# A change to a kernel

A Trainium2 kernel in raw Bass. Each change is traced through the code before it is run; then its result is given, and at the end why.

## The inputs

From the reference program:

~~~python
D_MODEL = 1024
BATCH = 1
SEQ = 512
DEPTH = 4
N_MIXERS = 3
N_ATTN_LAYERS = (DEPTH + 2) // 3
N_CONV_LAYERS = (DEPTH + 1) // 3
N_POOL_LAYERS = DEPTH // 3
N_HEADS = 8
HEAD_DIM = D_MODEL // N_HEADS // 2
ROT_DIM = HEAD_DIM // 4
ROPE_THETA = 500000.0
Q_BLOCK = 128
LAMBDA_STD = 0.1
CONV_WIDTH = 31
POOL_WINDOWS = (2, 4, 8, 16)
N_POOL_GROUPS = len(POOL_WINDOWS)
POOL_GROUP = D_MODEL // N_POOL_GROUPS
D_FF = int(math.ceil(8 * D_MODEL / 3 / 256) * 256)
ALPHA = float((2 * DEPTH) ** 0.25)
BETA = float((8 * DEPTH) ** -0.25)
LN_EPS = 1e-5
kernel_name = 'hybrid_diffattn_conformer_pool_deepnorm'
_drawn_inputs = setup_inputs
def setup_inputs(seed: int = 0) -> dict:
    key = jax.random.key(seed)
    ks = jax.random.split(key, 24)
    D = D_MODEL
    f32 = jnp.float32
    nrm = lambda k, shape, s: jax.random.normal(k, shape, f32) * s
    return {
        'x': nrm(ks[0], (BATCH, SEQ, D), 1.0),
        'attn_wqkv': nrm(ks[1], (N_ATTN_LAYERS, D, 3 * D), D ** -0.5),
        'attn_wo': nrm(ks[2], (N_ATTN_LAYERS, D, D), BETA * D ** -0.5),
        'attn_lambda': nrm(ks[3], (N_ATTN_LAYERS, 4, HEAD_DIM), LAMBDA_STD),
        'attn_subln_g': 1.0 + nrm(ks[4], (N_ATTN_LAYERS, 2 * HEAD_DIM), 0.02),
        'conv_pw1_w': nrm(ks[5], (N_CONV_LAYERS, D, 2 * D), D ** -0.5),
        'conv_pw1_b': nrm(ks[6], (N_CONV_LAYERS, 2 * D), 0.02),
        'conv_dw_w': nrm(ks[7], (N_CONV_LAYERS, CONV_WIDTH, D), CONV_WIDTH ** -0.5),
        'conv_dw_b': nrm(ks[8], (N_CONV_LAYERS, D), 0.02),
        'conv_ln_g': 1.0 + nrm(ks[9], (N_CONV_LAYERS, D), 0.02),
        'conv_ln_b': nrm(ks[10], (N_CONV_LAYERS, D), 0.02),
        'conv_pw2_w': nrm(ks[11], (N_CONV_LAYERS, D, D), BETA * D ** -0.5),
        'conv_pw2_b': nrm(ks[12], (N_CONV_LAYERS, D), 0.02),
        'pool_w': nrm(ks[13], (N_POOL_LAYERS, N_POOL_GROUPS, POOL_GROUP, POOL_GROUP), BETA * POOL_GROUP ** -0.5),
        'pool_b': nrm(ks[14], (N_POOL_LAYERS, D), 0.02),
        'pool_scale': 1.0 + nrm(ks[15], (N_POOL_LAYERS, D), 0.1),
        'ffn_w13': nrm(ks[16], (DEPTH, D, 2 * D_FF), D ** -0.5),
        'ffn_w2': nrm(ks[17], (DEPTH, D_FF, D), BETA * D_FF ** -0.5),
        'ln1_g': 1.0 + nrm(ks[18], (DEPTH, D), 0.02),
        'ln1_b': nrm(ks[19], (DEPTH, D), 0.02),
        'ln2_g': 1.0 + nrm(ks[20], (DEPTH, D), 0.02),
        'ln2_b': nrm(ks[21], (DEPTH, D), 0.02),
    }
def setup_inputs(seed=0):
    import zlib
    import numpy as np
    out = dict(_drawn_inputs(seed))
    spreads = {}
    factors = {'attn_lambda': 5.94,
     'attn_subln_g': 22.256,
     'conv_pw1_b': 8.0,
     'conv_dw_b': 8.0,
     'conv_ln_g': 24.937,
     'conv_ln_b': 23.495,
     'conv_pw2_b': 4.548,
     'pool_b': 4.57,
     'pool_scale': 3.584}
    for name, (base, spread) in spreads.items():
        noise = np.random.default_rng([zlib.crc32(name.encode()), seed]).standard_normal(out[name].shape)
        drawn = base * np.exp(spread * noise) if base else spread * noise
        out[name] = __import__('jax').numpy.asarray(drawn.astype(out[name].dtype))
    for name, factor in factors.items():
        out[name] = (out[name] * factor).astype(out[name].dtype)
    return out
~~~

## The kernel

This version passes the check below. Parts that the changes do not touch are left out, as marked.

~~~python
import math
from contextlib import ExitStack
import numpy as np
import concourse.bass as bass
from concourse import mybir
D, SEQ, DEPTH = 1024, 512, 4
P = 128
KD = D // P
TB = SEQ // P
BANK = 512
HEADS, HD = 8, 64
ROT = HD // 4
# ... lines 13 to 16 left out
FC = DFF // P
# ... lines 18 to 76 left out
    for before in range(u - RING, -1, -1):
# ... lines 78 to 80 left out
def form_order():
    order = []
    for p in range(SEVENS):
        if p == 0:
            order += [(p, f) for f in ("A11", "A12", "S2", "S1", "S3")]
        else:
            order += [(p, "A11"), (p - 1, "A22"), (p - 1, "S4"), (p, "A12"), (p, "S2"), (p, "S1"), (p, "S3")]
# ... lines 88 to 90 left out
G_A1, G_S1, G_S23, G_A22, G_S4 = range(5)
FORM_GROUP = {"A11": G_A1, "A12": G_A1, "S1": G_S1, "S2": G_S23, "S3": G_S23, "A22": G_A22, "S4": G_S4}
FORM_PLACE = {"A11": (0, 0), "A12": (0, 1), "S2": (1, 0), "S3": (1, 1), "A22": (2, 0), "S4": (2, 1), "S1": (3, 0)}
T3, T1, T2, T4 = range(4)
# ... lines 95 to 118 left out
def build(nc, x, wqkv, wo, lam, pw1, cln_g, cln_b, pw2, pw2_b, pool_w, pool_b, pool_s, w13, w2, g1, b1, g2, b2,
# ... lines 120 to 194 left out
    t_raw = hid[:, (FC - 8) * SEQ:FC * SEQ].rearrange("p (f k n) -> p f k n", f=4, k=4)
# ... lines 196 to 238 left out
    t_raw_done, t_sum_done, t_hi_done, t_lo_done = sem("t_raw_done"), sem("t_sum_done"), sem("t_hi_done"), sem("t_lo_done")
# ... lines 240 to 242 left out
    u2_done, u3_done, c22_done, c21_done, c12_done = (sem("u2_done"), sem("u3_done"), sem("c22_done"), sem("c21_done"),
                                                       sem("c12_done"))
# ... lines 245 to 287 left out
    def _(sp):
# ... lines 289 to 317 left out
        def load_up(i):
            u0 = unit0[i, "up"]
            for c in range(FC):
                for h in range(2):
                    u = u0 + 2 * c + h
                    src = by_columns(w13[i], h * DFF + c * P)
                    if SEVEN_FROM <= c - 2 < SEVEN_TO:
                        p = SEVENS * i + c - 2 - SEVEN_FROM
                        sp.wait_ge(form_lo[G_S4], p + 1)
                        sp.wait_ge(form_lo[G_S1], p + 1)
# ... lines 328 to 330 left out
        def load_down(i):
            u0 = unit0[i, "down"]
            sp.wait_ge(form_lo[G_S4], SEVENS * (i + 1) - 1)
            sp.wait_ge(form_lo[G_S1], SEVENS * (i + 1) - 1)
# ... lines 335 to 337 left out
            sp.wait_ge(form_lo[G_S1], SEVENS * (i + 1))
# ... lines 339 to 355 left out
        for i in range(DEPTH):
# ... lines 357 to 363 left out
            elif mixer == "convolution":
# ... lines 365 to 377 left out
    def _(pool):
# ... lines 379 to 386 left out
        for i in range(DEPTH):
            mixer = MIXER[i % 3]
            for half, (g, b) in enumerate(((g1, b1), (g2, b2))):
# ... lines 390 to 404 left out
                if half == 1:
                    pool.wait_ge(xT_hi_done, turned_before(n + 1))
                    pool.wait_ge(xT_lo_done, turned_before(n + 1))
                    for p in range(SEVENS):
# ... lines 409 to 414 left out
                        if m:
                            pool.wait_ge(form_lo[G_S23], m)
# ... lines 417 to 462 left out
    def _(act):
        def split_w(u, i=None, scale=RING):
            r = u % RING
            step = 0 if i is None else i * scale
            turns = 0 if i is None else i * (16 * (scale // RING))
            act.wait_ge(raw_loaded[r], turns + loaded(u))
            if slot_user_before(u) is not None:
                act.wait_ge(w_used, step + (slot_user_before(u) + 1))
            nc.scalar.activation(weight_hi(u), raw[:, r, :], ACT.Copy).then_inc(w_hi_done, 1)
        def split_a(src, slot):
            nc.scalar.activation(a_hi[:, slot, :], src, ACT.Copy).then_inc(a_hi_done, 1)
        def transposed(b, s):
            t = order_of(b - 1)[s]
            act.wait_ge(xT_ready, TB * b + s + 1)
            src = ps[:, 2 * t:2 * t + 2, :].rearrange("p b (k n) -> p (b k) n", n=P)
            if to_pooling(b):
                nc.scalar.activation(pT[:, :, t * P:(t + 1) * P], src, ACT.Copy).then_inc(pT_done, 1)
            else:
                nc.scalar.activation(xT_hi[:, :, t * P:(t + 1) * P], src, ACT.Copy).then_inc(xT_hi_done, 1)
        def up(i, stage, n, func, bias, beside=None):
            u0, g0, bank = unit0[i, stage], gated_before(i, stage), up_bank(i, stage)
            which = 0 if stage == "up" else 1
            last_done = (lambda: None)
            def pair(c, it=None):
                for k in range(1 if c == 0 else 0, 2):
                    split_w(u0 + 2 * c + LEAD + k, it)
                if beside and c:
                    beside(c - 1)
                step = 0 if it is None else it * RING
                act.wait_ge(w_used, step + (u0 + 2 * c + which + 1))
                if g0 + c >= 2:
                    act.wait_ge(gated, (0 if it is None else it * 2) + (g0 + c - 1))
                kind = dict(bias=bias(c)) if bias else {}
                nc.scalar.activation(gate[:, c % 2, :], ps[:, bank + 2 * (c % 2) + which, :], func, **kind).then_inc(gate_done, 1)
            def activated(c):
                act.wait_ge(w_used, u0 + 2 * c + which + 1)
                if g0 + c >= 2:
                    act.wait_ge(gated, g0 + c - 1)
                nc.scalar.activation(gate[:, c % 2, :], ps[:, bank + 2 * (c % 2) + which, :], func).then_inc(gate_done, 1)
            def turned_hi(r):
                act.wait_ge(t_sum_done, 4 * i + r + 1)
                nc.scalar.activation(t_hi[:, (T3, T1, T2, T4)[r], :, :], t_raw[:, (T3, T1, T2, T4)[r], :, :], ACT.Copy).then_inc(t_hi_done, 1)
            def form_high(p, g):
                m, (ug, uu) = SEVENS * i + p, seven_units(i, p)
                top, low = raw[:, ug % RING, :], raw[:, uu % RING, :]
                if g == G_A1:
                    act.wait_ge(raw_loaded[ug % RING], loaded(ug))
                    free, src, to = "A12", top, w_hi[:, seven_slot(i, 0), :]
                elif g == G_S1:
                    act.wait_ge(form_sum, 4 * m + 1)
                    free, src, to = "S1", low[:, 0:BANK], form(w_hi, i, "S1")
                elif g == G_S23:
                    act.wait_ge(form_sum, 4 * m + 3)
                    free, src, to = "S3", s23[:, :, :].rearrange("p h n -> p (h n)"), w_hi[:, seven_slot(i, 1), :]
                elif g == G_A22:
                    act.wait_ge(raw_loaded[uu % RING], loaded(uu))
                    free, src, to = "A22", low[:, BANK:2 * BANK], form(w_hi, i, "A22")
                else:
                    act.wait_ge(form_sum, 4 * m + 4)
                    free, src, to = "S4", top[:, BANK:2 * BANK], form(w_hi, i, "S4")
                if p:
                    act.wait_ge(form_used, used(i, p - 1, free))
                else:
                    act.wait_ge(w_used, u0 + 2 * SEVEN_FROM - RING + {"A12": 1, "S3": 2, "A22": 3, "S4": 3, "S1": 4}[free])
                nc.scalar.activation(to, src, ACT.Copy).then_inc(form_hi[g], 1)
            def keep_first(p):
                act.wait_ge(form_used, used(i, p, "A11"))
                if p == 0:
                    act.wait_ge(w_used, u0 + 2 * SEVEN_FROM)
                if p > 1:
                    act.wait_ge(c21_done, SEVENS * i + p - 1)
                nc.scalar.activation(sums_kept(i)[0][:, p % 2, :], ps[:, seven_bank(i), 0:HALF], ACT.Copy).then_inc(kept, 1)
            def first_tokens(p):
                c = SEVEN_FROM + p
                act.wait_ge(form_used, used(i, p, "A12"))
                act.wait_ge(gated, g0 + c - 1)
                nc.scalar.activation(gate[:, c % 2, 0:HALF], ps[:, seven_bank(i), 0:HALF], func).then_inc(head_done, 1)
            def last_tokens(p):
                c = SEVEN_FROM + p
                act.wait_ge(c12_done, SEVENS * i + p + 1)
                nc.scalar.activation(gate[:, c % 2, HALF:SEQ], gate[:, c % 2, HALF:SEQ], func).then_inc(gate_done, 1)
            if bias is None:
# ... lines 545 to 558 stand in the diff
                    form_high(p, G_S1)
                    form_high(p, G_S23)
                    keep_first(p)
                    form_high(p, G_A22)
                    form_high(p, G_S4)
                    last_tokens(p - 1)
                    first_tokens(p)
                after, last = u0 + 2 * SEVEN_TO, SEVENS - 1
                act.wait_ge(form_used, used(i, last, "A12"))
                split_w(after)
                act.wait_ge(form_used, used(i, last, "S1"))
                act.wait_ge(gated, g0 + 1)
                split_a(hid[:, 0:SEQ], 0)
                act.wait_ge(form_used, used(i, last, "S3"))
                split_w(after + 1)
                act.wait_ge(gated, g0 + 2)
                split_a(hid[:, SEQ:2 * SEQ], 1)
                last_tokens(last)
                act.wait_ge(form_used, used(i, last, "S4"))
                act.wait_ge(gated, g0 + n)
            else:
                for c in range(n):
                    pair(c)
        def down(i, stage, n, base, arrived):
            u0 = unit0[i, stage]
            def chunk(c, it=None):
                arrived(c, it)
                if c >= RING:
                    act.wait_ge(w_used, (0 if it is None else it * RING) + (u0 + c - RING + 1))
                src = hid[:, base + c * SEQ:base + (c + 1) * SEQ] if it is None else \
                    hid[:, bass.ds(it * (RING * SEQ) + (base + c * SEQ), SEQ)]
                split_a(src, c % RING)
            body = n - TAIL - LEAD
            for c in range(body % RING):
                split_w(u0 + c + LEAD)
                chunk(c + LEAD)
            k = body % RING
            if body >= RING:
                with act.Fori(0, body // RING) as it:
                    for c in range(k, k + RING):
                        split_w(u0 + c + LEAD, it)
                        chunk(c + LEAD, it)
            for c in range(body, body + TAIL):
                split_w(u0 + c + LEAD)
                chunk(c + LEAD)
        def blocks(i, half):
            b = 2 * i + half + 1
            def squares(s):
                t = order_of(b - 1)[s]
                act.wait_ge(mean_ready, TB * (b - 1) + s + 1)
                nc.scalar.activation(ps[:, 2 * t:2 * t + 2, :], x_nat[:, t, :].rearrange("p (b n) -> p b n", b=2), ACT.Square,
                                     bias=neg_mean[:, s % 2:s % 2 + 1], accum_out=sq_sum[:, s % 2:s % 2 + 1]).then_inc(sq_done, 1)
            if b == 2 * DEPTH:
                for s in range(TB):
                    squares(s)
                return
            if to_pooling(b):
                act.wait_ge(a_lo_done, chunks_before(i, "down") + FC)
            elif half or MIXER[i % 3] != "pooling":
                for k in range(AHEAD):
                    split_w(next_unit(i, half) + k)
            squares(0)
            for s in range(TB):
                if s < TB - 1:
                    squares(s + 1)
                if s == TB - 1 and to_pooling(b):
                    for k in range(AHEAD):
                        split_w(next_unit(i, half) + k)
                elif s == TB - 1:
                    split_w(next_unit(i, half) + AHEAD)
                transposed(b, s)
        transposed(0, 0)
        split_w(0)
        transposed(0, 1)
        for k in range(1, AHEAD + 1):
            split_w(k)
        transposed(0, 2)
        transposed(0, 3)
        heads = 0
        for i in range(DEPTH):
# ... lines 639 to 744 left out
            elif mixer == "convolution":
# ... lines 746 to 784 left out
    def _(dve):
# ... lines 786 to 816 left out
        def normalise(i, half, s, last_unit, onward):
# ... lines 818 to 822 left out
            elif mixer == "pooling":
# ... lines 824 to 922 left out
        for i in range(DEPTH):
# ... lines 924 to 1040 left out
            elif mixer == "convolution":
# ... lines 1042 to 1069 left out
                x_at, y_at = 0, 0
                for c in range(KD):
                    for k in range(1 if c == 0 else 0, 2):
                        split_w(u0 + 2 * c + LEAD + k)
                    if c == 1:
                        dve.wait_ge(gated, g0 + 1)
                        for m in range(ALONE):
                            tap(0, m)
                        x_at = ALONE
                    if c == KD - 1:
                        glued(c)
                    if c >= 2:
                        dve.wait_ge(gated, g0 + c)
                        for m in range(PACE):
                            tap(1, y_at + m)
                            tap(0, x_at + m)
                        x_at, y_at = x_at + PACE, y_at + PACE
                    if c < KD - 1:
                        glued(c)
                dve.wait_ge(gated, g0 + KD)
                while y_at < totals[1]:
                    tap(1, y_at)
                    y_at += 1
                    if x_at < totals[0]:
                        tap(0, x_at)
                        x_at += 1
                def centred(s, t):
                    dve.wait_ge(conv_ready, s + 1)
                    for h in range(2):
                        st = nc.vector.bn_stats(stats[:, s % 2, h, :], ps[:, 2 * t + h, :])
                    link(st)
                    link(nc.vector.bn_aggr(mean_var[:, s % 2, :], stats[:, s % 2, :, :].rearrange("p h n -> p (h n)")))
                    nc.vector.tensor_scalar(var_eps[:, s % 2:s % 2 + 1], mean_var[:, s % 2, 1:2], EPS, None, ALU.add).then_inc(cvar_done, 1)
                    if s == 0:
                        dve.wait_ge(mix_loaded, 48)
                    nc.vector.scalar_tensor_tensor(z_nat(t), ps[:, 2 * t:2 * t + 2, :].rearrange("p b n -> p (b n)"),
                                                   mean_var[:, s % 2, 0:1], cln_g_rows, ALU.subtract, ALU.mult).then_inc(ccentred, 1)
                def scaled(s, t):
                    dve.wait_ge(crstd_done, s + 1)
                    dve.wait_ge(ccentred, s + 1)
                    nc.vector.scalar_tensor_tensor(z_nat(t), z_nat(t), rstd[:, s % 2:s % 2 + 1], cln_b_rows,
                                                   ALU.mult, ALU.add).then_inc(cnormed, 1)
                def back_lo(s, t):
                    dve.wait_ge(chi_done, s + 1)
                    src = ps[:, 2 * t:2 * t + 2, :].rearrange("p b (k n) -> p (b k) n", n=P)
                    at = slice(t * P, (t + 1) * P)
                    nc.vector.tensor_tensor(xT_lo[:, :, at], src, xT_hi[:, :, at].bitcast(f32), ALU.subtract).then_inc(clo_done, 1)
                w0 = unit0[i, "pw2"]
                for s, t in enumerate(ORDER):
                    centred(s, t)
                    scaled(s, t)
                    if s:
                        back_lo(s - 1, ORDER[s - 1])
                    if s == 1:
                        for c in range(LEAD, RING):
                            split_w(w0 + c)
                back_lo(TB - 1, ORDER[TB - 1])
                for c in range(RING, KD):
                    split_w(w0 + c)
                blocks(i, 0, unit0[i, "pw2"] + KD - 1)
            else:
                blocks(i, 0, None)
            u0, g0 = unit0[i, "up"], gated_before(i, "up")
            bank = up_bank(i, "up")
            def pair(c, it=None):
                for k in range(1 if c == 0 else 0, 2):
                    split_w(u0 + 2 * c + LEAD + k, it)
                dve.wait_ge(gate_done, (0 if it is None else it * 2) + (g0 + c + 1))
                dve.wait_ge(w_used, (0 if it is None else it * RING) + (u0 + 2 * c + 2))
                dst = hid[:, c * SEQ:(c + 1) * SEQ] if it is None else hid[:, bass.ds(it * (2 * SEQ) + c * SEQ, SEQ)]
                nc.vector.tensor_tensor(dst, gate[:, c % 2, :], ps[:, bank + 2 * (c % 2) + 1, :], ALU.mult).then_inc(gated, 1)
            def gating(c):
                dve.wait_ge(gate_done, g0 + c + 1)
                dve.wait_ge(w_used, u0 + 2 * c + 2)
                nc.vector.tensor_tensor(hid[:, c * SEQ:(c + 1) * SEQ], gate[:, c % 2, :], ps[:, bank + 2 * (c % 2) + 1, :], ALU.mult).then_inc(gated, 1)
            def tokens_whole():
                turns = turned_before(2 * i + 2)
                dve.wait_ge(xT_hi_done, turns)
                dve.wait_ge(xT_lo_done, turns)
                for r, (k0, at) in enumerate(((4, HALF), (0, HALF), (0, 0), (4, 0))):
# ... lines 1150 to 1162 stand in the diff
            def turned_lo(r):
                dve.wait_ge(t_hi_done, 4 * i + r + 1)
                nc.vector.tensor_tensor(t_lo[:, LOW_PLACE[r], :, :], t_raw[:, r, :, :], t_hi[:, r, :, :].bitcast(f32), ALU.subtract).then_inc(t_lo_done, 1)
            def form_low(p, g):
                m, (ug, uu) = SEVENS * i + p, seven_units(i, p)
                top, low = raw[:, ug % RING, :], raw[:, uu % RING, :]
                dve.wait_ge(form_hi[g], m + 1)
                if g == G_A1:
                    src, hi, to = top, w_hi[:, seven_slot(i, 0), :], w_lo[:, seven_slot(i, 0), :]
                elif g == G_S23:
                    src, hi, to = s23[:, :, :].rearrange("p h n -> p (h n)"), w_hi[:, seven_slot(i, 1), :], w_lo[:, seven_slot(i, 1), :]
                else:
                    f = {G_S1: "S1", G_A22: "A22", G_S4: "S4"}[g]
                    src = {G_S1: low[:, 0:BANK], G_A22: low[:, BANK:2 * BANK], G_S4: top[:, BANK:2 * BANK]}[g]
                    hi, to = form(w_hi, i, f), form(w_lo, i, f)
                nc.vector.tensor_tensor(to, src, hi.bitcast(f32), ALU.subtract).then_inc(form_lo[g], 1)
            X, Y, Z = seven_bank(i), seven_bank(i) + 1, seven_bank(i) + 2
            firsts, (u2, u3) = sums_kept(i)[0], (sums_kept(i)[1][:, h, :] for h in range(2))
            def make_u2(p):
                dve.wait_ge(kept, SEVENS * i + p + 1)
                dve.wait_ge(form_used, used(i, p, "S2"))
                nc.vector.tensor_tensor(u2, firsts[:, p % 2, :], ps[:, Y, 0:HALF], ALU.add).then_inc(u2_done, 1)
            def make_u3_c22(p):
                c = SEVEN_FROM + p
                dve.wait_ge(form_used, used(i, p, "S3"))
                nc.vector.tensor_tensor(u3, firsts[:, p % 2, :], ps[:, Y, 0:HALF], ALU.add).then_inc(u3_done, 1)
                dve.wait_ge(u3_done, SEVENS * i + p + 1)
                nc.vector.tensor_tensor(hid[:, c * SEQ + HALF:(c + 1) * SEQ], u3, ps[:, Z, 0:HALF], ALU.add).then_inc(c22_done, 1)
            def make_c21(p):
                c = SEVEN_FROM + p
                dve.wait_ge(form_used, used(i, p, "A22"))
                nc.vector.tensor_tensor(hid[:, c * SEQ:c * SEQ + HALF], firsts[:, p % 2, :], ps[:, Y, 0:HALF], ALU.add).then_inc(c21_done, 1)
            def make_c12(p):
                c = SEVEN_FROM + p
                dve.wait_ge(form_used, used(i, p, "S4"))
                dve.wait_ge(u2_done, SEVENS * i + p + 1)
                nc.vector.tensor_tensor(gate[:, c % 2, HALF:SEQ], u2, ps[:, Z, 0:HALF], ALU.add).then_inc(c12_done, 1)
            def gating_seven(p):
                c = SEVEN_FROM + p
                dve.wait_ge(gate_done, g0 + c + 1)
                dve.wait_ge(c21_done, SEVENS * i + p + 1)
                dve.wait_ge(c22_done, SEVENS * i + p + 1)
                both = hid[:, c * SEQ:(c + 1) * SEQ]
                nc.vector.tensor_tensor(both, gate[:, c % 2, :], both, ALU.mult).then_inc(gated, 1)
            split_w(u0 + AHEAD + 1)
            tokens_whole()
# ... lines 1209 to 1223 stand in the diff
                form_low(p, G_S1)
                form_low(p, G_S23)
                make_c21(p - 1)
                form_low(p, G_A22)
                make_c12(p - 1)
                form_low(p, G_S4)
                gating_seven(p - 1)
                make_u2(p)
            after, last = u0 + 2 * SEVEN_TO, SEVENS - 1
            split_w(after)
            split_a(hid[:, 0:SEQ], 0, chunks_before(i, "down") + 1)
            make_u3_c22(last)
            split_w(after + 1)
            if to_pooling(2 * i + 2):
                dve.wait_ge(form_lo[G_S23], SEVENS * (i + 1))
                nc.vector.memset(zeros[:, :], 0.0).then_inc(zeroed, 1)
            make_c21(last)
            split_a(hid[:, SEQ:2 * SEQ], 1, chunks_before(i, "down") + 2)
            make_c12(last)
            gating_seven(last)
            down(i, "down", FC, 0)
            blocks(i, 1, unit0[i, "down"] + FC - 1)
    @block.tensor
    def _(pe):
        def exact(dst, lhs, rhs, start, stop, check=False):
            nc.tensor.matmul(dst, lhs[0], rhs[0], start=start, stop=False, skip_group_check=check)
            nc.tensor.matmul(dst, lhs[0], rhs[1], start=False, stop=False, skip_group_check=check)
            return nc.tensor.matmul(dst, lhs[1], rhs[0], start=False, stop=stop, skip_group_check=check)
        def split_ready(u, it=None):
            step = 0 if it is None else it * RING
            pe.wait_ge(w_hi_done, step + (u + 1))
            pe.wait_ge(w_lo_done, step + (u + 1))
        def up_unit(u, bank, it=None, part=None):
            if not part:
                split_ready(u, it)
            ks = range(KD) if part is None else range(part * KD // 4, (part + 1) * KD // 4)
            for k in ks:
                w = [x[:, k * P:(k + 1) * P] for x in (weight_hi(u), weight_lo(u))]
                m = exact(ps[:, bank, :], w, (xT_hi[:, k, :], xT_lo[:, k, :]), k == 0, k == KD - 1)
            if part in (None, 3):
                m.then_inc(w_used, 1)
        def up_columns(u, bank, at):
            split_ready(u)
            for k in range(KD):
                w = [x[:, k * P:(k + 1) * P] for x in (weight_hi(u), weight_lo(u))]
                m = exact(ps[:, bank, at], w, (xT_hi[:, k, at], xT_lo[:, k, at]), k == 0, k == KD - 1)
            return m
        def up(i, stage, n, first_down=None):
            u0, g0, bank = unit0[i, stage], gated_before(i, stage), up_bank(i, stage)
            b = 2 * i + (stage == "up")
            def pair(c, it=None):
                if g0 + c >= 2:
                    pe.wait_ge(gated, (0 if it is None else it * 2) + (g0 + c - 1))
                for s in range(2):
                    up_unit(u0 + 2 * c + s, bank + 2 * (c % 2) + s, it)
            turned(b)
            for k in range(AHEAD + 1):
                up_columns(u0 + k, bank + k, second_half(b)).then_inc(w_used, 1)
            X, Y, Z = seven_bank(i), seven_bank(i) + 1, seven_bank(i) + 2
            def tokens(f, k):
                if f in ("A11", "A12", "S4"):
                    k0, at = {"A11": (0, 0), "A12": (4, 0), "S4": (4, HALF)}[f]
                    return xT_hi[:, k0 + k, at:at + HALF], xT_lo[:, k0 + k, at:at + HALF]
                r = {"A22": T4, "S1": T1, "S2": T2, "S3": T3}[f]
                return t_hi[:, r, k, :], t_lo[:, LOW_PLACE[r], k, :]
            def product(p, f):
                m, g = SEVENS * i + p, FORM_GROUP[f]
                pe.wait_ge(form_hi[g], m + 1)
                pe.wait_ge(form_lo[g], m + 1)
                if f == "A11" and p:
                    pe.wait_ge(head_done, m)
# ... lines 1295 to 1306 stand in the diff
                    pe.wait_ge(u3_done, m + 1)
                elif f == "S4":
                    pe.wait_ge(c22_done, m + 1)
                dst = ps[:, {"A11": X, "A12": X, "S1": Z, "S4": Z}.get(f, Y), 0:HALF]
                hi, lo = form(w_hi, i, f), form(w_lo, i, f)
                for k in range(4):
                    at = slice(k * P, (k + 1) * P)
                    x_hi, x_lo = tokens(f, k)
                    ms = [nc.tensor.matmul(dst, hi[:, at], x_hi, start=k == 0 and f in ("A11", "S1", "S2"), stop=False, skip_group_check=True),
                          nc.tensor.matmul(dst, hi[:, at], x_lo, start=False, stop=False, skip_group_check=True),
                          nc.tensor.matmul(dst, lo[:, at], x_hi, start=False, stop=k == 3, skip_group_check=True)]
                    if k == 0 and (p, f) == (SEVENS - 1, "A11"):
                        for m, done in zip(ms, (w_hi_done, w_lo_done, w_used)):
                            m.then_inc(done, 2 * SEVENS)
                ms[-1].then_inc(form_used, 1)
            if stage == "up":
                order = form_order()
                product(*order[0])
                up_unit(u0 + AHEAD + 1, bank + AHEAD + 1)
                for p, f in order[1:-2]:
                    product(p, f)
                first_down(0)
                for p, f in order[-2:]:
                    product(p, f)
                first_down(1)
            else:
                up_unit(u0 + AHEAD + 1, bank + AHEAD + 1)
                for c in range(2, n):
                    pair(c)
        def down_block(acts, u, t, start, stop, half=None):
            lhs = [a[:, t * P:(t + 1) * P] for a in acts]
            for h in range(2):
                m = exact(ps[:, 2 * t + h, :], lhs, [w[:, h * BANK:(h + 1) * BANK] for w in (weight_hi(u), weight_lo(u))], start, stop)
            return m
        def chunk_ready(n, it=None):
            step = 0 if it is None else it * RING
            pe.wait_ge(a_hi_done, step + n)
            pe.wait_ge(a_lo_done, step + n)
        def turn(b, s):
            t = order_of(b - 1)[s]
            if b:
                pe.wait_ge(x_new, TB * (b - 1) + s + 1)
            else:
                pe.wait_ge(x_loaded[t], 16)
            for k in range(KD):
                m = nc.tensor.transpose(ps[:, 2 * t + k // 4, (k % 4) * P:(k % 4 + 1) * P], x_nat[:, t, k * P:(k + 1) * P], ident)
            m.then_inc(xT_ready, 1)
        def pool_turn(b, t):
            pe.wait_ge(x_new, TB * (b - 1) + t + 1)
            for h in range(2):
                for k in range(4):
                    c = 4 * h + k
                    g = c // (KD // GROUPS)
                    lo = g * P if t else B_FIRST + g * P
                    m = nc.tensor.matmul(ps[:, 2 * t + h, k * P:(k + 1) * P], x_nat[:, t, c * P:(c + 1) * P], band[:, lo:lo + P],
                                         start=k == 0, stop=k == 3 and t == 0)
                for k in range(4 if t else 0):
                    c = 4 * h + k
                    g = c // (KD // GROUPS)
                    m = nc.tensor.matmul(ps[:, 2 * t + h, k * P:k * P + EDGE], x_nat[:, t - 1, c * P:(c + 1) * P],
                                         band_edge[:, g * EDGE:(g + 1) * EDGE], start=False, stop=k == 3)
            m.then_inc(xT_ready, 1)
        def turned(b):
            pe.wait_ge(xT_hi_done, turned_before(b + 1))
            pe.wait_ge(xT_lo_done, turned_before(b + 1))
        def v_block(u0, c, t):
            return down_block((xT_hi[:, c, :], xT_lo[:, c, :]), u0 + c, t, c == 0, c == KD - 1)
        def ahead(b, k):
            i, stage = b // 2, "up" if b % 2 else UNITS[MIXER[b // 2 % 3]][0][0]
            u0 = unit0[i, stage]
            if stage == "v":
                split_ready(u0 + k)
                for s, t in enumerate(order_of(b - 1)[:2]):
                    if k == 0:
                        pe.wait_ge(xT_hi_done, turned_before(b) + s + 1)
                        pe.wait_ge(xT_lo_done, turned_before(b) + s + 1)
                    v_block(u0, k, t)
            else:
                if k == 0:
                    pe.wait_ge(xT_hi_done, turned_before(b) + 2)
# ... lines 1387 to 1394 left out
        def down(i, stage, n):
# ... lines 1396 to 1404 left out
            def second_down():
                pe.wait_ge(head_done, SEVENS * (i + 1))
                pe.wait_ge(c21_done, SEVENS * (i + 1))
                pe.wait_ge(c12_done, SEVENS * (i + 1))
# ... lines 1409 to 1424 left out
        def down_end(i, stage, n):
# ... lines 1426 to 1432 left out
            for s, t in enumerate(order_of(b - 1)):
# ... lines 1434 to 1455 left out
                elif s in (1, 2) and b < 2 * DEPTH:
# ... lines 1457 to 1470 left out
        for i in range(DEPTH):
            mixer = MIXER[i % 3]
            if mixer == "attention":
# ... lines 1474 to 1524 left out
                def values(j, c, it):
# ... lines 1526 to 1528 left out
                    elif c == 0 and j == HEADS - 1:
                        pe.wait_ge(oT_done, H0 + HEADS - 2)
                    elif c == 0 and H0 + j:
# ... lines 1532 to 1644 left out
            elif mixer == "convolution":
# ... lines 1646 to 1817 left out
~~~

## The check

Each version is built for the chip and then run in the instruction-level simulator with its race detector on. The run must end, and the outputs must be finite and agree with the reference within bounds. A version can fail by a data race, a semaphore race, a deadlock, NaN or inf, wrong values, a read of memory that it has not written, or a refusal by the build. The simulator fills memory that was never written with NaN and refuses most reads of bytes that still belong to an earlier tile.

## Change 1, to the kernel above

~~~diff
--- before.py
+++ after.py
@@ -545,14 +545,15 @@
                 split_w(u0 + AHEAD + 1)
                 form_high(0, G_A1)
                 activated(0)
+                form_high(0, G_S23)
+                for r in range(3):
+                    turned_hi(r)
                 keep_first(0)
-                form_high(0, G_S23)
-                for r in range(4):
-                    turned_hi(r)
+                form_high(0, G_S1)
                 activated(1)
-                form_high(0, G_S1)
                 form_high(0, G_A22)
                 form_high(0, G_S4)
+                turned_hi(3)
                 first_tokens(0)
                 for p in range(1, SEVENS):
                     form_high(p, G_A1)
@@ -1150,13 +1151,15 @@
                     nc.vector.tensor_tensor(t_raw[:, r, :, :], xT_hi[:, k0:k0 + 4, at:at + HALF].bitcast(f32),
                                             xT_lo[:, k0:k0 + 4, at:at + HALF].bitcast(f32), ALU.add).then_inc(t_raw_done, 1)
             def token_sums():
-                r22, r12, r11, r21 = (t_raw[:, r, :, :] for r in range(4))
+                r22, r12, r11 = (t_raw[:, r, :, :] for r in range(3))
                 dve.wait_ge(t_raw_done, 4 * i + 2)
                 nc.vector.tensor_tensor(r22, r22, r12, ALU.subtract).then_inc(t_sum_done, 1)
                 dve.wait_ge(t_raw_done, 4 * i + 3)
                 nc.vector.tensor_tensor(r12, r12, r11, ALU.subtract).then_inc(t_sum_done, 1)
                 dve.wait_ge(t_sum_done, 4 * i + 2)
                 nc.vector.tensor_tensor(r11, r22, r11, ALU.add).then_inc(t_sum_done, 1)
+            def last_sum():
+                r11, r21 = (t_raw[:, r, :, :] for r in (2, 3))
                 dve.wait_ge(t_raw_done, 4 * i + 4)
                 dve.wait_ge(t_sum_done, 4 * i + 3)
                 nc.vector.tensor_tensor(r21, r21, r11, ALU.subtract).then_inc(t_sum_done, 1)
@@ -1209,15 +1212,17 @@
             form_low(0, G_A1)
             token_sums()
             form_low(0, G_S23)
+            turned_lo(T2)
+            turned_lo(T1)
+            form_low(0, G_S1)
             gating(0)
-            for r in range(3):
-                turned_lo(r)
-            form_low(0, G_S1)
+            turned_lo(T3)
+            make_u2(0)
+            last_sum()
             gating(1)
-            turned_lo(3)
             form_low(0, G_A22)
             form_low(0, G_S4)
-            make_u2(0)
+            turned_lo(T4)
             for p in range(1, SEVENS):
                 form_low(p, G_A1)
                 make_u3_c22(p - 1)
@@ -1295,12 +1300,15 @@
                 elif f == "A12":
                     pe.wait_ge(kept, m + 1)
                 elif f == "S2":
-                    pe.wait_ge(t_lo_done, 4 * i + 3)
+                    pe.wait_ge(t_lo_done, 4 * i + 1)
                     if p:
                         pe.wait_ge(c21_done, m)
-                elif f == "S1" and p:
-                    pe.wait_ge(c12_done, m)
+                elif f == "S1":
+                    pe.wait_ge(t_lo_done, 4 * i + 2)
+                    if p:
+                        pe.wait_ge(c12_done, m)
                 elif f == "S3":
+                    pe.wait_ge(t_lo_done, 4 * i + 3)
                     pe.wait_ge(u2_done, m + 1)
                 elif f == "A22":
                     pe.wait_ge(t_lo_done, 4 * (i + 1))
~~~

### Trace

1. The diff, hunk by hunk.
 - ACT: `form_high(0, G_S23)` and `turned_hi(0..2)` move ahead of `keep_first(0)`. `form_high(0, G_S1)` moves ahead of `activated(1)`, and `turned_hi(3)` goes after `form_high(0, G_S4)`. Touched: `w_hi`, `t_hi`, `gate`, `t_hi_done`, `kept`, `form_hi`.
 - DVE: `token_sums` loses its fourth sum, which becomes `last_sum`; `t_raw`, `t_sum_done`.
 - DVE: lows now run T2, T1, S1's low, `gating(0)`, T3, `make_u2(0)`, `last_sum`, `gating(1)`, A22, S4, T4; `t_lo`, `t_lo_done`, PSUM Y.
 - PE: S2 waits `t_lo_done` for 4i+1, S1 for 4i+2, S3 for 4i+3; A22 keeps 4i+4.

2. Index meanings. `T3, T1, T2, T4 = range(4)` gives T3=0, T1=1, T2=2, T4=3. The sums write `r22` (0), `r12` (1), `r11` (2), `r21` (3). `turned_hi(r)` copies slot `(T3, T1, T2, T4)[r]`, which is slot r, so high increments arrive as T3, T1, T2, T4.

3. Do the PE thresholds name the right operand? Lows are issued T2, T1, T3, T4, all incrementing `t_lo_done` from DVE. For i=0 the counts are 1=T2, 2=T1, 3=T3, 4=T4. `tokens` gives S2 T2, S1 T1, S3 T3 and A22 T4. The waits are 1, 2, 3 and 4. For i=3 the base is 12 and the thresholds are 13 to 16. For p above 0 the counts are already met. The Trainium skill's page on PSUM states that the ScalarE and VectorE queues are strict FIFO, so the single-engine count identifies the instruction. Every operand matches.

4. Does a low read an unfinished high? `turned_lo(2)` waits `t_hi_done` 4i+3, which includes `turned_hi(2)`. `turned_lo(1)` waits 4i+2, `turned_lo(0)` 4i+1, and `turned_lo(3)` 4i+4. Each high waited `t_sum_done` 4i+r+1, so `t_raw` slot r is final. This closes for all four.

5. The split sum. `last_sum` waits `t_raw_done` 4i+4 and `t_sum_done` 4i+3, then writes slot 3 from slots 3 and 2. Slot 2 is the finished T2 sum, which nobody rewrites in between; its readers (`turned_hi(2)`, `turned_lo(2)`) only read. `turned_hi(3)` waits 4i+4, whose fourth increment is now this sum. The sum order is unchanged, so no count shifts. `t_raw` occupies the last eight chunks of `hid`. `gating(1)` writes chunk 1, and FC = 2816/128 = 22 puts `t_raw` at chunks 14 to 21. `gating(0)` and `gating(1)` do not touch it.

6. Does the new order deadlock at p=0? ACT: `form_high(A1)`, `activated(0)`, then S23, which needs `form_sum` 3 from Pool and `w_used` u0+2. Pool's printed wait in that loop, `form_lo[G_S23]`, binds only from m=1. DVE does `form_low(A1)`, three sums, `form_low(S23)`, which waits ACT's S23. ACT's `turned_hi(0..2)` need sums 1 to 3, issued before that wait. No cycle here.

7. Next `keep_first(0)` waits A11's `form_used` and `w_used` u0+4. PE issues A11, needing only A1 high and low, then `up_unit(u0 + AHEAD + 1, ...)`, whose halves both engines split first. So `kept` comes. ACT's S1 needs `form_sum` 1 and `w_used` u0+4, met; DVE's `form_low(S1)` follows.

8. `make_u2(0)` waits `kept` and S2's `form_used`. PE's A12 needs `kept`; S2 needs `form_lo[G_S23]` and `t_lo_done` 1, both earlier in DVE's queue. PE's S1 product needs its low and count 2, also earlier. S3 needs `u2_done` and count 3: `turned_lo(T3)` precedes `make_u2(0)`. Closed.

9. `gating(1)` waits `gate_done` g0+2, from `activated(1)`. ACT reaches it after S1; it wants `w_used` u0+3 and `gated` at g0, the previous total. `turned_hi(3)` waits `last_sum`, which stands before `gating(1)` and needs steps 5, 7 and 8. `first_tokens(0)` waits `gated` g0+1, from `gating(0)`. It then releases `head_done` for A11 of p=1, and PE's next A22(0) needs count 4 from `turned_lo(T4)`, ahead of `form_low(1, G_A1)`. Middle trips and the last, p=19, keep their ACT and DVE code. No loop of waits exists.

10. PSUM. S2 once followed `gating(0)` through count 3; now it may run beside it. S2 writes Y = `seven_bank(i)+1`, while `gating(0)` reads `bank+1` and `activated(0)` reads `bank`. Could Y or Z be one of those? The two bank functions are left out. The printed code runs `up_unit` into `bank+3` beside A11 in X, consistent with four and three separate banks. S1 in Z against `make_u2` reading Y uses different banks. S3 re-enters Y only after `u2_done`. No printed line shows an overlap.

11. Weight slots. S23's high formerly followed `keep_first`'s wait for u0+4. Its own wait, `u0 + 2*SEVEN_FROM - RING + 2`, is u0+2 with SEVEN_FROM 2 and RING 4, which frees slot 1, the place of S2 and S3. S1's slot 3 still has its own wait for u0+4. The raw sources are covered by `form_sum`. Closed.

12. What else did `keep_first(0)` order? The three highs and the lows T2 and T1 may now be written before the fourth up unit ends. Is any of `t_hi` or `t_lo` inside `xT_hi`, `xT_lo` or the fourth weight slot? Their allocation and `LOW_PLACE` are left out. T1, T2 and T3 are needed beside three live quarters of xT and all form slots through p=19, so three slots would not fit in xT's dead quarter; T3's low and T4's still follow u0+4. `kept` and `u2` still wait for `kept` and `w_used` u0+4 themselves. Nothing printed shows a conflict.

13. `gate` reuse: `activated(1)` writes half 1, `first_tokens(0)` half 0 after `gated` g0+1. `make_c12(0)` writes half 0 in DVE order after `gating(0)`. The covering waits remain.

14. Weighing. Counts, operands and waits agree, and the arithmetic is unchanged. The riskiest new access is the S2 product reading `t_lo` T2 while other lows are pending; `pe.wait_ge(t_lo_done, 4 * i + 1)` with T2 issued first closes it. The residual risk is hidden aliasing of `t_hi`, `t_lo` or the banks. The forecast is a pass.

Verdict before the run: it passes the check (chance of passing: 79 in 100).

### Result

The version passed the check. It also gave the right result on a Trainium2 chip.

## Why change 1 passed

A near version deadlocked:

~~~text
DeadlockException: Deadlock detected!
simulate(): machine quiescent with 10 timeline(s) still parked — deadlock:
  Core 0: ACT waits for DVE, DVE waits for ACT.
  The program has branches, so an instruction said to be still to come may never run.
  Core 0: ACT is stuck at I-2662 (Activation, kernel.py:504): t_sum_done (Sem178) is 3 and must be >= 4. DVE I-6336 (TensorTensor, kernel.py:1164) would add 1, but comes 7 instructions after I-6325, where DVE is stuck; 12 more instructions would add to it.
[cut]
~~~

From that version to this one:

~~~diff
--- before.py
+++ after.py
@@ -546,12 +546,13 @@
                 form_high(0, G_A1)
                 activated(0)
+                form_high(0, G_S23)
+                for r in range(3):
+                    turned_hi(r)
                 keep_first(0)
-                form_high(0, G_S23)
-                for r in range(4):
-                    turned_hi(r)
+                form_high(0, G_S1)
                 activated(1)
-                form_high(0, G_S1)
                 form_high(0, G_A22)
                 form_high(0, G_S4)
+                turned_hi(3)
                 first_tokens(0)
                 for p in range(1, SEVENS):
~~~

The change opens a new dependence in every layer, first met at `i = 0`. `last_sum()` now stands on the DVE after `form_low(0, G_S1)`, and that low waits for `form_hi[G_S1]`. The ACT must therefore issue `form_high(0, G_S1)` before it asks for the fourth token sum. In this version `turned_hi(3)` comes after `form_high(0, G_S1)` and `form_high(0, G_S4)`, so every earlier ACT wait can be met while the DVE advances to the fourth sum.

The near version shows the other order. Its ACT ran `for r in range(4)` before `form_high(0, G_S1)`. The message has ACT stuck at I-2662 with `t_sum_done` 3 where 4 is needed, which is `turned_hi(3)` with i = 0. The missing increment, DVE I-6336, lies after the instruction where the DVE is stuck, I-6325. The message names no DVE wait, but it says that the DVE waits for the ACT. Of the DVE's waits on the ACT up to `last_sum()`, only the one for `form_hi[G_S1]` in `form_low(0, G_S1)` has its increment behind the stuck ACT instruction.

The rule comes from the code and the message: each of the two queues waited for an increment that stood behind the other's blocked wait. On the low side, issue order T2, T1, T3, T4 matches the PE thresholds `4 * i + 1`, `4 * i + 2`, `4 * i + 3` and `4 * (i + 1)`.

The trace in hindsight. The forecast was right. Steps 6 to 9 decided it: step 9 placed `last_sum` before `gating(1)`, and step 7 had the ACT's S1 free to issue. Together they exclude the cycle of the near version, though step 9 did not spell out that `turned_hi(3)` must follow S1's high. Steps 3 to 5 settled the counts and the split sum. Steps 10 and 12 rested on left-out bank functions, allocations and `LOW_PLACE`; step 11's slot 1 and the last trip p=19 use constants that are not printed. The simulator pass, with its race detector on, and the correct chip run speak against the feared aliasing on the schedules that were run.

To carry over. When one engine's producer is moved behind a wait on a second engine, check that the second engine issues what that wait needs before it waits for the moved producer's own count.
